# A change to a kernel

A Trainium2 kernel in Tile for eight cores. Each change is traced through the code before it is run; then its result is given, and at the end why.

## The inputs

From the reference program:

~~~python
D_MODEL = 1024
BATCH = 1
SEQ = 1024
DEPTH = 1
HEAD_DIM = 64
ATTN_HEADS = 8
ATTN_KV_HEADS = 2
ATTN_GROUP = ATTN_HEADS // ATTN_KV_HEADS
RET_HEADS = 8
ATTN_WIDTH = ATTN_HEADS * HEAD_DIM
KV_WIDTH = ATTN_KV_HEADS * HEAD_DIM
RET_WIDTH = RET_HEADS * HEAD_DIM
MIX_WIDTH = ATTN_WIDTH + RET_WIDTH
IN_PROJ = ATTN_WIDTH + 2 * KV_WIDTH + 4 * RET_WIDTH
WINDOW = 128
BLOCK = 128
RET_CHUNK = 128
ROPE_THETA = 10000.0
D_FF = -(-8 * D_MODEL // (3 * 256)) * 256
EPS = 1e-6
NEG_INF = -1e30
kernel_name = "hymba_swa_retention_encoder_block"
_drawn_inputs = setup_float32
def setup_float32(seed: int = 0) -> dict:
    key = jax.random.key(0)
    ks = jax.random.split(key, 16)
    f32 = jnp.float32
    nrm = lambda k, shape, fan_in: jax.random.normal(k, shape, f32) * fan_in ** -0.5
    base_decay = np.log(1.0 - 2.0 ** (-5.0 - np.arange(RET_HEADS))).astype(np.float32)
    base_decay = jnp.asarray(base_decay)[None, :]
    return {
        "x": jax.random.normal(ks[0], (BATCH, SEQ, D_MODEL), f32),
        "attn_norm_w": 1.0 + 0.02 * jax.random.normal(ks[1], (DEPTH, D_MODEL), f32),
        "w_in": nrm(ks[2], (DEPTH, D_MODEL, IN_PROJ), D_MODEL),
        "q_norm_w": 1.0 + 0.02 * jax.random.normal(ks[3], (DEPTH, HEAD_DIM), f32),
        "k_norm_w": 1.0 + 0.02 * jax.random.normal(ks[4], (DEPTH, HEAD_DIM), f32),
        "attn_sink": 0.5 * jax.random.normal(ks[5], (DEPTH, ATTN_HEADS), f32),
        "ret_log_decay_fwd": base_decay * (1.0 + 0.05 * jax.random.normal(ks[6], (DEPTH, RET_HEADS), f32)),
        "ret_log_decay_bwd": base_decay * (1.0 + 0.05 * jax.random.normal(ks[7], (DEPTH, RET_HEADS), f32)),
        "ret_norm_w": 1.0 + 0.02 * jax.random.normal(ks[8], (DEPTH, RET_WIDTH), f32),
        "w_out": nrm(ks[9], (DEPTH, MIX_WIDTH, D_MODEL), MIX_WIDTH),
        "ffn_norm_w": 1.0 + 0.02 * jax.random.normal(ks[10], (DEPTH, D_MODEL), f32),
        "w_gate": nrm(ks[11], (DEPTH, D_MODEL, D_FF), D_MODEL),
        "w_up": nrm(ks[12], (DEPTH, D_MODEL, D_FF), D_MODEL),
        "w_down": nrm(ks[13], (DEPTH, D_FF, D_MODEL), D_FF),
    }
def setup_float32(seed=0):
    import zlib
    import numpy as np
    out = dict(_drawn_inputs(seed))
    spreads = {}
    factors = {'attn_norm_w': 2.84,
     'q_norm_w': 8.0,
     'k_norm_w': 8.0,
     'attn_sink': 8.0,
     'ret_norm_w': 6.842,
     'ffn_norm_w': 4.222}
    for name, (base, spread) in spreads.items():
        noise = np.random.default_rng([zlib.crc32(name.encode()), seed]).standard_normal(out[name].shape)
        drawn = base * np.exp(spread * noise) if base else spread * noise
        out[name] = __import__('jax').numpy.asarray(drawn.astype(out[name].dtype))
    for name, factor in factors.items():
        out[name] = (out[name] * factor).astype(out[name].dtype)
    return out
def setup_inputs():
    return {k: jnp.asarray(v).astype(jnp.bfloat16) for k, v in setup_float32(0).items()}
~~~

## The kernel

This version passes the check below. Parts that the changes do not touch are left out, as marked.

~~~python
from contextlib import ExitStack
import numpy as np
import ml_dtypes
from concourse import bass, mybir
from concourse.libnrt import PhysicalAddress, get_dma_mask_from_physical, logical_to_physical_core_id
BF = mybir.dt.bfloat16
F32 = mybir.dt.float32
ALL = [list(range(8))]
ACTF = mybir.ActivationFunctionType
OP = mybir.AluOpType
AX = mybir.AxisListType
EPS = 1e-6
NEG = -1e30
def input_shard_spec():
    return {
        "x": (None, ("core_a", "core_b"), None),
        "w_gate": (None, None, "hbm"),
        "w_up": (None, None, "hbm"),
        "w_down": (None, "hbm", None),
    }
C_E1D, C_E2D, C_EX = 0, 128, 256
C_T = 384
C_ROPE = 420
C_MASK = C_ROPE + 512
C_N = C_MASK + 768
def _tables():
    bt = np.zeros((8, 128, C_N), np.float32)
    ft = np.zeros((8, 128, 2, 2, 64), np.float32)
# ... lines 29 to 54 stand in the diff
            bw = (qq - q - 1) if qq > q else None
            for r in range(128):
                if fwd_rows[r]:
                    if fw is None:
                        T3[r, 4 + k] = NEG
                    else:
                        T1[r, 4 + k] = 256 * fw
                else:
                    if bw is None:
                        T3[r, 4 + k] = NEG
# ... lines 65 to 73 stand in the diff
                ok = (np.abs(kp - qp) <= 128) & (kp >= 0) & (kp < 1024)
                s = C_MASK + tl * 384 + j * 128
                t[:, s:s + 128] = np.where(ok, 0.0, NEG)
            ang = (blk[tl] * 128 + i)[:, None] * inv[None, :]
            cs = np.concatenate([np.cos(ang), np.cos(ang)], -1)
            sn = np.concatenate([-np.sin(ang), np.sin(ang)], -1)
            ft[c, :, tl, 0] = cs; ft[c, :, tl, 1] = sn
            s = C_ROPE + tl * 256
            t[:, s:s + 64] = cs; t[:, s + 64:s + 128] = sn
            t[:, s + 128:s + 192] = cs * 0.125; t[:, s + 192:s + 256] = sn * 0.125
# ... lines 84 to 89 left out
def _send(cc, ph, rank, to, src, dst, sem):
    pa = PhysicalAddress.from_phys(ph[to])
    cc.remote_dma_fused([bass.RemoteDMATransfer(
        dma_engine_mask=_mask(ph, rank, to), srcs=[src],
        dsts=[bass.Dst(dst, rid=pa.rid, pnc=pa.pnc, write_sem=sem.sem)])])
def swap_with_sibling(tc, cc, r, dst, src):
    for arm in tc.SwitchCoreId([mybir.EngineType.Pool], n=256):
        rank, ph = _peers(arm)
        _send(cc, ph, rank, rank ^ 1, src, dst, r)
    cc.wait_inc(r, 16, acquire=[dst])
def gather_to_first(tc, cc, r, dst, src):
    for arm in tc.SwitchCoreId([mybir.EngineType.Pool], n=256):
        rank, ph = _peers(arm)
        _send(cc, ph, rank, 0, src, dst[:, rank, :], r)
        if rank == 0:
            cc.wait_inc(r, sum(bin(_mask(ph, k, 0)).count("1") for k in range(8)), acquire=[dst])
def all_gather(cc, r, dst, src):
    cc.remote_dma_broadcast_einops(dst, src, remote_sem=r, repeat="R p f -> S p R f")
    cc.wait_inc(r, 16, acquire=[dst])
def kernel(tc, ins, outs):
# ... lines 110 to 115 left out
    def after(a, b):
        tc.add_manual_dep(a.ins, b.ins.name, mybir.DependencyInfo(
            mybir.DependencyClass.Sync, mybir.DependencyReason.DATA), reason="load pacing")
    with tc.sbuf_pool(name="sb", bufs=1) as sb, tc.sbuf_pool(name="wk", bufs=2) as wk, \
            tc.psum_pool(name="ps", bufs=1) as ps, ExitStack() as stack:
        def mm(nm="mm"):
            return ps.tile([128, 512], F32, name="mm", tag="mm", bufs=6)
        def tp():
            return ps.tile([128, 1024], BF, name="tp", tag="tp", bufs=2)
        nrow = sb.tile([16, 128], BF, name="nrow")
        idn_t = sb.tile([128, 128], BF, name="idn")
        xx = sb.tile([128, 2, 1024], BF, name="xx")
# ... lines 128 to 135 left out
        qkw = sb.tile([128, 2, 64], BF, name="qkw")
        wq = sb.tile([128, 8, 512], BF, name="wq", tag="wq")
        wrg = sb.tile([128, 8, 256], BF, name="wrg", tag="wrg")
        rnw = sb.tile([128, 4, 64], BF, name="rnw")
        idn = idn_t[:]
        def ld(out, in_):
            nc.sync.dma_start(out=out, in_=in_)
        ld(xx[:, 0, :], x[0, 0:128, :])
        ld(idn_t[:], itab[:, :])
        ld(xx[:, 1, :], x[0, 128:256, :])
        ld(nrow[0:8, :], ins["attn_norm_w"][0].rearrange("(k p) -> k p", p=128))
        pid = nc.partition_id()
        par = pid % 2
        oth = 1 - par
        nc.scalar.dma_start(out=wak[:, :, 0:64], in_=w_in[:, :, bass.ds(512 + par * 64, 64)])
        nc.scalar.dma_start(out=wak[:, :, 64:128], in_=w_in[:, :, bass.ds(640 + par * 64, 64)])
        nc.scalar.preload_act_table_set("exp_and_others")
        tsrc = btab[bass.ds(pid, 1)].rearrange("o p c -> p (o c)")
        for i, k in enumerate((0, 4)):
            ld(wkv[:, k:k + 4, 0:256], w_in[:, k:k + 4, bass.ds(1280 + par * 256, 256)])
# ... lines 156 to 161 stand in the diff
                ld(tb[:, 0:C_MASK], tsrc[:, 0:C_MASK])
# ... lines 163 to 203 stand in the diff
            return wd
        mhalf = sb.tile([128, 16], F32, name="mhalf")
        nc.vector.memset(mhalf[:], -0.5)
        def rsqrt(dst, src, n):
            nc.gpsimd.tensor_tensor(out=dst, in0=src, in1=mhalf[:, 0:n], op=OP.pow)
        ex = sb.tile([128, 388], BF, name="ex")
        exf = sb.tile([128, 256], BF, name="exf")
# ... lines 211 to 219 stand in the diff
        wr = sb.tile([128, 2, 2, 2, 64], F32, name="wr")
        def rope_table(eng, i):
            for t in range(2):
                eng.tensor_tensor(out=wr[:, t, i, 0, :], in0=ff[:, t, 0, :], in1=qkw[:, i, :], op=OP.mult)
                eng.tensor_tensor(out=wr[:, t, i, 1, :].rearrange("p (a b) -> p a b", a=2),
                                  in0=ff[:, t, 1, :].rearrange("p (a b) -> p a b", a=2),
                                  in1=qkw[:, i, :].rearrange("p (a b) -> p a b", a=2)[:, ::-1, :], op=OP.mult)
        def warm(n):
            p_ = mm()
            for i in range(n):
                nc.tensor.matmul(p_[:], lhsT=zero[:, 0:128], rhs=zero[:], start=True, stop=True)
# ... lines 231 to 233 left out
        nw = sb.tile([128, 16], F32, name="nw")
# ... lines 235 to 240 left out
        def x_square(t):
            sq = wk.tile([128, 1024], BF, name="sq", bufs=1)
# ... lines 243 to 276 left out
        def proj(t, w, n):
            p_ = mm()
            for k in range(8):
                nc.tensor.matmul(p_[:, 0:n], lhsT=xT[t][:, k, :], rhs=w[:, k, 0:n], start=k == 0, stop=k == 7)
            return p_
# ... lines 282 to 292 left out
        for k0 in (0, 4):
# ... lines 294 to 299 left out
        ep2 = sb.tile([128, 2], F32, name="ep2")
        nc.vector.tensor_scalar_mul(ep2[:], ms[:], EPS)
        rx = [r2[:, t:t + 1] for t in range(2)]
        epsx = [ep2[:, t:t + 1] for t in range(2)]
# ... lines 304 to 306 left out
        for t in range(2):
            sq = wk.tile([128, 64], F32, name="ksq")
            nc.scalar.activation(sq[:], pak[t][:, 0:64], ACTF.Square, accum_out=kss[:, t:t + 1])
        for t in range(2):
            nc.scalar.activation(ex[:, 256 + 66 * t:320 + 66 * t], pak[t][:, 64:128], ACTF.Copy, scale=rx[t])
        for t in range(2):
            nc.vector.tensor_scalar(out=kms[:, t:t + 1], in0=kss[:, t:t + 1], scalar1=1.0 / 64, scalar2=epsx[t], op0=OP.mult, op1=OP.add)
        fk = sb.tile([128, 2], F32, name="fk")
        rsqrt(fk[:], kms[:], 2)
        for t in range(2):
            t1, t2 = rope(pak[t][:, 0:64].unsqueeze(1), wr[:, t, 1, 0, :], wr[:, t, 1, 1, :], 1, F32, "ak")
            k_ = wk.tile([128, 64], F32, name="ks")
            nc.vector.tensor_tensor(out=k_[:], in0=t1[:, 0, :], in1=t2[:, 0, :], op=OP.add)
            ks.append(k_)
# ... lines 321 to 334 stand in the diff
            krv = sb.tile([128, 2, 4, 64], BF, name=f"krv{t}")
            nc.scalar.activation(krv[:], pkv[t][:].rearrange("p (a h d) -> p a h d", a=2, h=4), ACTF.Copy, scale=rx[t])
            c = C_ROPE + t * 256 + 128
            t1, t2 = rope(krv[:, 0], tb[:, c:c + 64], tb[:, c + 64:c + 128], 4, BF, "rk")
            k2 = sb.tile([128, 4, 64], BF, name=f"rk{t}")
            nc.vector.tensor_tensor(out=k2[:], in0=t1[:], in1=t2[:], op=OP.add)
            kz = sb.tile([128, 4, 2, 64], BF, name=f"kz{t}")
            for a, eng in ((1, nc.gpsimd), (0, nc.vector)):
                eng.tensor_tensor(out=kz[:, :, a, :], in0=k2[:], in1=g9[:, a, :].unsqueeze(2).to_broadcast([128, 4, 64]), op=OP.mult)
            for h in (2 * t, 2 * t + 1):
# ... lines 345 to 357 stand in the diff
        nc.vector.tensor_tensor(out=f1[:], in0=kvp[:, 0], in1=bc(3), op=OP.mult)
        nc.vector.tensor_tensor(out=f2[:], in0=kvp[:, 1], in1=bc(4), op=OP.mult)
        nc.vector.tensor_tensor(out=h4(exf[:]), in0=f1[:], in1=f2[:], op=OP.add)
# ... lines 361 to 373 stand in the diff
        qss = sb.tile([128, 2, 4], F32, name="qss")
        qms = sb.tile([128, 2, 4], F32, name="qms")
        st = []
        for t in range(2):
            av = h4(pq[t][:, 0:256])
            qr = wk.tile([128, 4, 64], BF, name="qr")
            for h in range(4):
                sq = wk.tile([128, 64], F32, name="qsq")
                nc.scalar.activation(sq[:], av[:, h], ACTF.Square, accum_out=qss[:, t, h:h + 1])
            nc.scalar.activation(qr[:], h4(pq[t][:, 256:512]), ACTF.Copy, scale=rx[t])
            if t == 0:
                nc.scalar.activation(DT[:], ea[:], ACTF.Exp)
                nc.scalar.activation(kv[:], kvp[:], ACTF.Copy)
# ... lines 387 to 393 stand in the diff
            c = C_ROPE + t * 256
            t1, t2 = rope(qr[:], tb[:, c:c + 64], tb[:, c + 64:c + 128], 4, BF, "rq")
            qd = wk.tile([128, 4, 2, 64], BF, name="qd")
            nc.vector.tensor_tensor(out=qd[:], in0=t1[:].unsqueeze(2).to_broadcast([128, 4, 2, 64]),
                                    in1=t2[:].unsqueeze(2).to_broadcast([128, 4, 2, 64]), op=OP.add)
            st.append((qa, qd))
        pend = []
        def gate(t):
            z = wk.tile([128, 256], BF, name="rgz")
            th = wk.tile([128, 256], BF, name="rgt")
            nc.scalar.activation(th[:], prg[t][:, 0:256], ACTF.Tanh, scale=hr2[:, t:t + 1])
            nc.scalar.activation(z[:], prg[t][:, 0:256], ACTF.Copy, scale=hr2[:, t:t + 1])
            pend.append((z, th))
        def gate_pool(t):
            z, th = pend[t]
            zw = wk.tile([128, 256], BF, name="rgw")
            nc.gpsimd.tensor_tensor(out=zw[:], in0=z[:], in1=rnw[:].rearrange("p a b -> p (a b)"), op=OP.mult)
            s_ = sb.tile([128, 4, 64], BF, name=f"sg{t}")
# ... lines 412 to 415 left out
        def q_transposes(t):
            qa, qd = st[t]
            pt = tp()
            for j in range(2):
                nc.tensor.transpose(pt[:, j * 128:(j + 1) * 128], qa[:, 2 * j:2 * j + 2, :].rearrange("p a d -> p (a d)"), idn)
            big = sb.tile([128, 8, 128], BF, name=f"qkT{t}", tag=f"qkT{t}")
            nc.scalar.activation(big[:, 0:2, :], pt[:, 0:256].rearrange("p (k n) -> p k n", k=2), ACTF.Copy)
            for j in range(2):
                nc.tensor.transpose(pt[:, 256 + j * 128:384 + j * 128], rk[t][:, 2 * j:2 * j + 2, :].rearrange("p a d -> p (a d)"), idn)
            for h in range(4):
                nc.tensor.transpose(pt[:, 512 + h * 128:640 + h * 128], qd[:, h, :, :].rearrange("p a d -> p (a d)"), idn)
            nc.scalar.activation(big[:, 2:8, :], pt[:, 256:1024].rearrange("p (k n) -> p k n", k=6), ACTF.Copy)
            aqT.append(big[:, 0:2, :]); rkT.append(big[:, 2:4, :]); rqT.append(big[:, 4:8, :])
        prg.append(proj(0, wrg, 256))
# ... lines 430 to 449 stand in the diff
            for h in range(4):
                nc.tensor.matmul(s2[h % 2][:, (h // 2) * 128:(h // 2) * 128 + 128], lhsT=rkT[t][rows(h), h // 2, :], rhs=rqT[t][rows(h), h, :], start=True, stop=True)
            sd = sb.tile([128, 4, 128], BF, name=f"sd{t}")
            for a in range(2):
                nc.vector.tensor_tensor(out=sd[:].rearrange("p (j a) n -> p a j n", a=2)[:, a], in0=h4(s2[a][:])[:, 0:2],
                                        in1=DT[:].rearrange("p (j a) n -> p a j n", a=2)[:, a], op=OP.mult)
            return sd
        def qk_local(t):
            s4 = [mm() for h in range(4)]
            for h in range(4):
                nc.tensor.matmul(s4[h][:, 0:256], lhsT=aqT[t][rows(h), h // 2, :], rhs=ex[rows(h), 0:256], start=True, stop=True)
            return s4
        def qk_halo(t, s4):
            for h in range(4):
                nc.tensor.matmul(s4[h][:, 256:384], lhsT=aqT[t][rows(h), h // 2, :], rhs=halo[t][rows(h), 0:128], start=True, stop=True)
        rin = sb.tile([128, 4, 64], F32, name="rin")
        for k in range(1, 4):
            src = agf[:, bass.ds((pid + 2 * k) % 8, 1), :].rearrange("p o (h d) -> p (o h) d", h=4)
            if k == 1:
                nc.gpsimd.tensor_tensor(out=rin[:], in0=src, in1=bc(5), op=OP.mult)
            else:
                tmp = wk.tile([128, 4, 64], F32, name="rtmp", tag="f256", bufs=4)
                nc.gpsimd.tensor_tensor(out=tmp[:], in0=src, in1=bc(4 + k), op=OP.mult)
                nc.gpsimd.tensor_tensor(out=rin[:], in0=rin[:], in1=tmp[:], op=OP.add)
        grin = sb.tile([128, 4, 64], F32, name="grin")
        gin = nc.gpsimd.tensor_tensor(out=grin[:], in0=rin[:], in1=bc(2), op=OP.mult)
        St = [sb.tile([128, 4, 64], BF, name=f"St{t}") for t in range(2)]
# ... lines 477 to 487 stand in the diff
            msk, mraw = st
            cm = C_MASK + t * 384
            for h in hs:
                mk = wk.tile([128, 384], F32, name="mk", tag="mk", bufs=6)
                nc.vector.tensor_tensor_reduce(out=mk[:], in0=s4[h][:, 0:384], in1=tb[:, cm:cm + 384], scale=sc[t][:, h:h + 1], scalar=NEG,
                                               op0=OP.add, op1=OP.max, accum_out=mraw[:, h:h + 1])
                msk.append(mk)
            return st
        def attn_shift(t, mraw):
            nm_ = sb.tile([128, 4], F32, name=f"nm{t}")
            nc.vector.scalar_tensor_tensor(out=nm_[:], in0=mraw[:], scalar=-1.0, in1=nsink[:], op0=OP.mult, op1=OP.min)
            es = sb.tile([128, 4], F32, name=f"es{t}")
            nc.vector.tensor_tensor(out=es[:], in0=nm_[:], in1=nsink[:], op=OP.subtract)
            return nm_, es
        def attn_exp(t, st, dve):
# ... lines 503 to 529 left out
        def attn_out(t, st, y):
            op_, es = st
            ov = op_[:, 0:260].rearrange("p (h d) -> p h d", h=4)
            den = sb.tile([128, 4], F32, name=f"den{t}")
            nc.vector.tensor_tensor(out=den[:], in0=ov[:, :, 64], in1=es[:], op=OP.add)
            rd = sb.tile([128, 4], F32, name=f"rd{t}")
            nc.vector.reciprocal(rd[:], den[:])
            nc.vector.tensor_tensor(out=y[:, 0:4, :], in0=ov[:, :, 0:64], in1=rd[:].unsqueeze(2).to_broadcast([128, 4, 64]), op=OP.mult)
        def ret_mm(t):
            o_ = mm()
            for h in range(4):
                nc.tensor.matmul(o_[:, h * 64:h * 64 + 64], lhsT=sds[t][:, h, :], rhs=rv[t][:, h, :], start=True, stop=False)
                nc.tensor.matmul(o_[:, h * 64:h * 64 + 64], lhsT=qxi[t][:, h, :], rhs=St[t][:, h, :], start=False, stop=True)
            return o_
        def ret_sq(t, o_):
            sq = wk.tile([128, 4, 64], F32, name="osq", tag="f256", bufs=4)
            nc.scalar.activation(sq[:], h4(o_[:, 0:256]), ACTF.Square)
            return sq
        def ret_norm2(items):
            oss = sb.tile([128, 2, 4], F32, name="oss")
            rr = sb.tile([128, 2, 4], F32, name="rr")
            for t, o_, sq in items:
                nc.vector.tensor_reduce(out=oss[:, t], in_=sq[:], axis=AX.X, op=OP.add)
            nc.vector.tensor_scalar(out=oss[:], in0=oss[:], scalar1=1.0 / 64, scalar2=EPS, op0=OP.mult, op1=OP.add)
            nc.gpsimd.tensor_tensor(out=rr[:], in0=oss[:], in1=mhalf[:, 0:8].rearrange("p (a b) -> p a b", a=2), op=OP.pow)
            def rest():
              res = {}
              for t, o_, sq in items:
                og = wk.tile([128, 4, 64], F32, name="og", tag="f256", bufs=4)
                nc.vector.tensor_tensor(out=og[:], in0=h4(o_[:, 0:256]), in1=sg[t][:], op=OP.mult)
                res[t] = (og, rr[:, t])
              return res
            return rest
        def ret_out(t, st, y):
            og, rr = st
            nc.vector.tensor_tensor(out=y[:, 4:8, :], in0=og[:], in1=rr.unsqueeze(2).to_broadcast([128, 4, 64]), op=OP.mult)
        ys = [sb.tile([128, 8, 64], BF, name=f"y{t}") for t in range(2)]
        yTs = [sb.tile([128, 4, 128], BF, name=f"yT{t}") for t in range(2)]
        def y_tr(t, part, eng):
            pt = tp()
            for c in range(2):
                nc.tensor.transpose(pt[:, c * 128:(c + 1) * 128], ys[t][:, 4 * part + 2 * c:4 * part + 2 * c + 2, :].rearrange("p a d -> p (a d)"), idn)
            pv = pt[:, 0:256].rearrange("p (c n) -> p c n", c=2)
            dst = yTs[t][:, 2 * part:2 * part + 2, :]
            if eng:
# ... lines 575 to 655 stand in the diff
        for i, (a, b) in enumerate(PIECES):
            if i % 2 == 0:
                gp = sb.tile([128, 2, 8, 256], BF, name=f"gat{i}", tag=f"wo{i // 2}")
            gats.append(gp[:, i % 2])
            drs.append(sb.tile([128, b - a], BF, name=f"drecv{i}"))
            dss.append(sb.tile([128, b - a], BF, name=f"dsib{i}"))
        for g in gats:
# ... lines 663 to 715 stand in the diff
        sib_part(1)
        own_part(0)
        sib_part(2)
        own_part(1)
        sib_part(3)
        own_part(2)
        own_part(3)
        stack.pop_all().close()
~~~

## The check

Each version is built for the chip and then run in the instruction-level simulator with its race detector on. The run must end, and the outputs must be finite and agree with the reference within bounds. A version can fail by a data race, a semaphore race, a deadlock, NaN or inf, wrong values, a read of memory that it has not written, or a refusal by the build. The simulator fills memory that was never written with NaN and refuses most reads of bytes that still belong to an earlier tile. Tile gives a tile its slot at its first write; tiles of one tag take their slots in the order in which the code first writes them, while other ready work may be reordered; a deadlock over slots is found when the kernel is built.

## Change 1, to the kernel above

~~~diff
--- before.py
+++ after.py
@@ -29,26 +29,22 @@
     i = np.arange(128)
     inv = 10000.0 ** (-np.arange(0, 64, 2) / 64.0)
     for c in range(8):
-        q, p = c // 2, c % 2
-        blk = [c, c ^ 1, None]
+        q = c // 2
+        blk = [2 * q, 2 * q + 1]
         m, n = i[:, None], i[None, :]
         t = bt[c]
         t[:, C_E1D:C_E1D + 128] = np.maximum(n - m, 0)
         t[:, C_E2D:C_E2D + 128] = np.maximum(m - n, 0)
-        fwd_rows = (i < 64) == (p == 0)
+        fwd_rows = i < 64
         t[:, C_EX:C_EX + 128] = np.where(fwd_rows[:, None], n + 1, 128 - n)
         t[:, C_T + 27] = fwd_rows
         t[:, C_T + 28] = ~fwd_rows
         T1 = np.zeros((128, 9)); T2 = np.zeros((128, 9)); T3 = np.zeros((128, 9))
-        for a in range(2):
-            if (a == 0) == (p == 0):
-                T1[:, a] = 127 - i
-            else:
-                T2[:, a] = i
-        isA = i < 64
+        T1[:, 0] = 127 - i
+        T2[:, 1] = i
         T1[:, 2] = np.where(fwd_rows, 128, 0); T2[:, 2] = np.where(fwd_rows, 0, 128)
-        T1[:, 3] = np.where(isA & fwd_rows, 128, 0); T2[:, 3] = np.where(isA & ~fwd_rows, 128, 0)
-        T1[:, 4] = np.where(~isA & fwd_rows, 128, 0); T2[:, 4] = np.where(~isA & ~fwd_rows, 128, 0)
+        T1[:, 3] = np.where(fwd_rows, 128, 0)
+        T2[:, 4] = np.where(fwd_rows, 0, 128)
         for k in range(1, 4):
             qq = (q + k) % 4
             fw = (q - 1 - qq) if qq < q else None
@@ -65,9 +61,9 @@
                     else:
                         T2[r, 4 + k] = 256 * bw
         t[:, C_T:C_T + 9] = T1; t[:, C_T + 9:C_T + 18] = T2; t[:, C_T + 18:C_T + 27] = T3
-        halo = [c - 1 if p == 0 else c + 1, c + 2 if p == 0 else c - 2]
+        halo = [2 * q - 1, 2 * q + 2]
         for tl in range(2):
-            kb = [c, c ^ 1, halo[tl]]
+            kb = [2 * q, 2 * q + 1, halo[tl]]
             for j, b in enumerate(kb):
                 kp = b * 128 + n
                 qp = blk[tl] * 128 + m
@@ -156,6 +152,7 @@
             ld(wkv[:, k:k + 4, 256:512], w_in[:, k:k + 4, bass.ds(1792 + par * 256, 256)])
             if i == 0:
                 ld(ff[:].rearrange("p a b c -> p (a b c)"), ftab[bass.ds(pid, 1)].rearrange("o p c -> p (o c)"))
+                ld(qkw[:, 0, :], ins["q_norm_w"][0:1, :].to_broadcast([128, 64]))
                 ld(qkw[:, 1, :], ins["k_norm_w"][0:1, :].to_broadcast([128, 64]))
                 ld(dec[:, 0, :], ins["ret_log_decay_fwd"][0:1, bass.ds(par * 4, 4)].to_broadcast([128, 4]))
                 ld(dec[:, 1, :], ins["ret_log_decay_bwd"][0:1, bass.ds(par * 4, 4)].to_broadcast([128, 4]))
@@ -163,41 +160,42 @@
         for k in (0, 4):
             ld(wq[:, k:k + 4, 0:256], w_in[:, k:k + 4, bass.ds(par * 256, 256)])
             ld(wq[:, k:k + 4, 256:512], w_in[:, k:k + 4, bass.ds(768 + par * 256, 256)])
-        ld(qkw[:, 0, :], ins["q_norm_w"][0:1, :].to_broadcast([128, 64]))
         ld(wrg[:], w_in[:, :, bass.ds(2304 + par * 256, 256)])
         ld(tb[:, C_MASK:C_N], tsrc[:, C_MASK:C_N])
         ld(dec[:, 2, :], ins["attn_sink"][0:1, bass.ds(par * 4, 4)].to_broadcast([128, 4]))
         ld(rnw[:].rearrange("p a b -> p (a b)"), ins["ret_norm_w"][0:1, bass.ds(par * 256, 256)].to_broadcast([128, 256]))
         ld(nrow[8:16, :], ins["ffn_norm_w"][0].rearrange("(k p) -> k p", p=128))
-        xsel = [xx[:, bass.ds(par, 1), :], xx[:, bass.ds(oth, 1), :]]
-        xsel = [a.rearrange("p o f -> p (o f)") for a in xsel]
+        xsel = [xx[:, 0, :], xx[:, 1, :]]
         w_out = ins["w_out"][0]
         wo = [sb.tile([128, 4, 1024], BF, name=f"wo{i}", tag=f"wo{i}") for i in range(2)]
         wg = sb.tile([128, 8, 1408], BF, name="wg")
         wu = sb.tile([128, 8, 1408], BF, name="wu")
+        paced = []
+        def pace(a, dep):
+            after(a, dep)
+            if len(paced) >= 2:
+                after(a, paced[-2])
+            paced.append(a)
         def load_wo(dep):
-            last = None
             for i, pr in enumerate((par, oth)):
                 for hf in range(2):
-                    last = nc.sync.dma_start(out=wo[i][:, 2 * hf:2 * hf + 2, :],
-                                             in_=w_out[bass.ds(512 * hf + pr * 256, 256), :].rearrange("(c p) f -> p c f", p=128))
-                    after(last, dep)
-            return last
+                    pace(nc.sync.dma_start(out=wo[i][:, 2 * hf:2 * hf + 2, :],
+                                           in_=w_out[bass.ds(512 * hf + pr * 256, 256), :].rearrange("(c p) f -> p c f", p=128)), dep)
         GU = [(0, 3), (3, 6), (6, 9), (9, 11)]
         def load_gu(i, dep):
             a, b = GU[i]
-            for w, nm in ((wg, "w_gate"), (wu, "w_up")):
-                for k in (0, 4):
-                    last = nc.sync.dma_start(out=w[:, k:k + 4, a * 128:b * 128],
-                                             in_=ins[nm][0].rearrange("(k p) c -> p k c", p=128)[:, k:k + 4, a * 128:b * 128])
-                    after(last, dep)
-            return last
+            for k in (0, 4):
+                for w, nm in ((wg, "w_gate"), (wu, "w_up")):
+                    pace(nc.sync.dma_start(out=w[:, k:k + 4, a * 128:b * 128],
+                                           in_=ins[nm][0].rearrange("(k p) c -> p k c", p=128)[:, k:k + 4, a * 128:b * 128]), dep)
         def load_wd(dep):
             wd = [None] * 11
             j = 0
             for tag, n in (("wkv", 4), ("wak", 1), ("wq", 4), ("wrg", 2)):
                 w = sb.tile([128, n, 1024], BF, name="wd" + tag, tag=tag)
-                after(nc.sync.dma_start(out=w[:], in_=ins["w_down"][0, j * 128:(j + n) * 128, :].rearrange("(k p) c -> p k c", p=128)), dep)
+                for a in range(0, n, 2):
+                    b = min(n, a + 2)
+                    pace(nc.sync.dma_start(out=w[:, a:b, :], in_=ins["w_down"][0, (j + a) * 128:(j + b) * 128, :].rearrange("(k p) c -> p k c", p=128)), dep)
                 for i in range(n):
                     wd[j + i] = w[:, i, :]
                 j += n
@@ -211,9 +209,9 @@
         agk = sb.tile([128, 8, 388], BF, name="agk", tag="agk")
         agf = sb.tile([128, 8, 256], BF, name="agf")
         nc.gpsimd.memset(ex[:, 256:388], 1.0)
-        yTr = sb.tile([128, 4, 128], BF, name="yTr")
+        yTr = [sb.tile([128, 4, 128], BF, name=f"yTr{t}") for t in range(2)]
         mT = sb.tile([128, 2, 8, 128], BF, name="mT")
-        cc = stack.enter_context(tc.collective(replica_groups=ALL, sems=4, shared_outs=[agk[:], agf[:], yTr[:], mT[:, 1]]))
+        cc = stack.enter_context(tc.collective(replica_groups=ALL, sems=4, shared_outs=[agk[:], agf[:], yTr[0][:], yTr[1][:]]))
         stack.enter_context(tc.manual_schedule(engines={mybir.EngineType.PE, mybir.EngineType.DVE, mybir.EngineType.Activation, mybir.EngineType.Pool}))
         bc = lambda i: g9[:, i, :].unsqueeze(2).to_broadcast([128, 4, 64])
         h4 = lambda a: a.rearrange("p (h d) -> p h d", h=4)
@@ -321,14 +319,11 @@
         nc.scalar.activation(g9[:], e9[:], ACTF.Exp)
         for h in range(4):
             ea_ops(h)
-        kps = tp()
+        kds = []
         for t in range(2):
             kd = wk.tile([128, 2, 64], BF, name="kd")
             nc.vector.tensor_scalar(out=kd[:], in0=ks[t][:].unsqueeze(1).to_broadcast([128, 2, 64]), scalar1=fk[:, t:t + 1], scalar2=None, op0=OP.mult)
-            nc.tensor.transpose(kps[:, t * 128:(t + 1) * 128], kd[:].rearrange("p a d -> p (a d)"), idn)
-        nc.vector.tensor_copy(ex[:, 0:256], kps[:, 0:256])
-        all_gather(cc, cc.sems[0], agk[:], ex[:])
-        rope_table(nc.gpsimd, 0)
+            kds.append(kd)
         rk, rv, kzs = [], [], []
         pq = []
         for t in range(2):
@@ -345,13 +340,16 @@
                 nc.scalar.activation(XI[:, h, :], tb[:, C_EX:C_EX + 128], ACTF.Exp, scale=lr[:, 0, h:h + 1])
             rk.append(k2); rv.append(krv[:, 1]); kzs.append(kz)
         pq.append(proj(0, wq, 512))
+        kps = tp()
+        for t in range(2):
+            nc.tensor.transpose(kps[:, t * 128:(t + 1) * 128], kds[t][:].rearrange("p a d -> p (a d)"), idn)
+        pq.append(proj(1, wq, 512))
         kvp = ps.tile([128, 2, 4, 64], F32, name="kvp", tag="mm", bufs=6)
         def kv_state(t):
             for h in range(4):
                 nc.tensor.matmul(kvp[:, t, h, :], lhsT=kzs[t][:, h, :, :].rearrange("p a d -> p (a d)"), rhs=rv[t][:, h, :], start=True, stop=True)
         kv_state(0)
         kv_state(1)
-        pq.append(proj(1, wq, 512))
         f1 = sb.tile([128, 4, 64], F32, name="f1")
         f2 = sb.tile([128, 4, 64], F32, name="f2")
         kv = sb.tile([128, 2, 4, 64], F32, name="kv")
@@ -361,13 +359,17 @@
         all_gather(cc, cc.sems[3], agf[:], exf[:])
         prg = []
         halo = [None, None]
-        slots = [(pid + 14 - par * 4) % 8, (pid + 2 + par * 4) % 8]
-        for t in (1, 0):
+        slots = [(pid + 6) % 8, (pid + 2) % 8]
+        for t in range(2):
             o = 1 - t
             hk = sb.tile([128, 194], BF, name=f"halo{t}")
             hc = nc.gpsimd.tensor_copy(hk[:, 0:128], agk[:, bass.ds(slots[t], 1), o * 128:(o + 1) * 128].rearrange("p o c -> p (o c)"))
             nc.gpsimd.tensor_copy(hk[:, 128:194], agk[:, bass.ds(slots[t], 1), 256 + o * 66:322 + o * 66].rearrange("p o c -> p (o c)"))
             halo[t] = hk
+        load_wo(hc)
+        load_gu(0, hc)
+        ep64 = sb.tile([128, 2], F32, name="ep64")
+        nc.vector.tensor_scalar_mul(ep64[:], ep2[:], 64.0)
         hr2 = sb.tile([128, 2], F32, name="hr2")
         nc.vector.tensor_scalar_mul(hr2[:], r2[:], 0.5)
         aqT, rqT, rkT, qxi, sc, sg = [], [], [], [None, None], [], []
@@ -387,7 +389,7 @@
             t1, t2 = rope(av, wr[:, t, 0, 0, :], wr[:, t, 0, 1, :], 4, F32, "aq")
             qa = wk.tile([128, 4, 64], BF, name="qa")
             nc.vector.tensor_tensor(out=qa[:], in0=t1[:], in1=t2[:], op=OP.add)
-            nc.vector.tensor_scalar(out=qms[:, t], in0=qss[:, t], scalar1=1.0 / 64, scalar2=epsx[t], op0=OP.mult, op1=OP.add)
+            nc.vector.tensor_scalar(out=qms[:, t], in0=qss[:, t], scalar1=1.0, scalar2=ep64[:, t:t + 1], op0=OP.mult, op1=OP.add)
             fq = sb.tile([128, 4], F32, name=f"fq{t}")
             rsqrt(fq[:], qms[:, t], 4)
             sc.append(fq)
@@ -430,20 +432,13 @@
         q_transposes(0)
         prg.append(proj(1, wrg, 256))
         gate(0)
+        gate(1)
         q_transposes(1)
-        gate(1)
-        nrp = tp()
-        nc.tensor.transpose(nrp[:, 0:16], nrow[:], idn[0:16, 0:16])
-        nc.vector.tensor_copy(nw[:, 8:16], nrp[:, 8:16])
         nc.vector.tensor_scalar_mul(nsink[:], dec[:, 2, :], -1.0)
         def mk_qxi(t):
             qx = sb.tile([128, 4, 128], BF, name=f"qxi{t}")
             nc.vector.tensor_tensor(out=qx[:], in0=rqT[t], in1=XI[:], op=OP.mult)
             qxi[t] = qx
-        def mk_sc(t):
-            s_ = sb.tile([128, 4], F32, name=f"sc{t}")
-            nc.vector.tensor_scalar_mul(s_[:], sc[t][:], 0.125)
-            sc[t] = s_
         rows = lambda h: slice((h % 2) * 64, (h % 2) * 64 + 64)
         def ret_scores(t):
             s2 = [mm(), mm()]
@@ -477,11 +472,6 @@
         A, B = slice(0, 64), slice(64, 128)
         gate_pool(0)
         gate_pool(1)
-        load_wo(gin)
-        load_gu(0, gin)
-        mk_sc(0)
-        mk_sc(1)
-        s4a = qk_local(1)
         def attn_max(t, s4, hs, st=None):
             if st is None:
                 st = ([], sb.tile([128, 4], F32, name=f"mraw{t}"))
@@ -575,81 +565,143 @@
                 nc.scalar.activation(dst, pv, ACTF.Copy)
             else:
                 nc.vector.tensor_copy(dst, pv)
-        qk_halo(1, s4a)
+        hb = sb.tile([128, 2, 1024], BF, name="hb")
+        hs = sb.tile([128, 2, 4], F32, name="hs")
+        hm = sb.tile([128, 2], F32, name="hm")
+        hr = sb.tile([128, 2], F32, name="hrs")
+        actT = sb.tile([128, 11, 2, 128], BF, name="actT")
+        def ret_norm(t, o_, sq):
+            oss = sb.tile([128, 4], F32, name=f"oss{t}")
+            rr = sb.tile([128, 4], F32, name=f"rr{t}")
+            nc.vector.tensor_reduce(out=oss[:], in_=sq[:], axis=AX.X, op=OP.add)
+            nc.vector.tensor_scalar(out=oss[:], in0=oss[:], scalar1=1.0 / 64, scalar2=EPS, op0=OP.mult, op1=OP.add)
+            rsqrt(rr[:], oss[:], 4)
+            return rr
+        def ret_gate(t, o_):
+            og = wk.tile([128, 4, 64], F32, name="og", tag="f256", bufs=4)
+            nc.vector.tensor_tensor(out=og[:], in0=h4(o_[:, 0:256]), in1=sg[t][:], op=OP.mult)
+            return og
+        def state_in(t):
+            R, O = (A, B) if t == 0 else (B, A)
+            nc.scalar.activation(St[t][R], rin[R], ACTF.Copy)
+            nc.vector.tensor_tensor(out=St[t][O], in0=grin[O], in1=kv[O, 1 - t], op=OP.add)
+        def out_proj(t, hp, recv):
+            for f in range(2):
+                for c in range(4):
+                    src, wi = (yTr[t], 1) if recv else (yTs[t], 0)
+                    nc.tensor.matmul(hp[f][:], lhsT=src[:, c, :], rhs=wo[wi][:, c, f * 512:(f + 1) * 512],
+                                     start=not recv and c == 0, stop=recv and c == 3)
+        def h_sum(t, hp):
+            for i, (a, b) in enumerate(((0, 256), (256, 512), (512, 768), (768, 1024))):
+                nc.vector.tensor_tensor(out=hb[:, t, a:b], in0=hp[a // 512][:, a % 512:a % 512 + b - a], in1=xsel[t][:, a:b], op=OP.add)
+                sq = wk.tile([128, 1024], BF, name="sq", bufs=1)
+                nc.scalar.activation(sq[:, a:b], hb[:, t, a:b], ACTF.Square, accum_out=hs[:, t, i:i + 1])
+            nc.vector.tensor_reduce(out=hm[:, t:t + 1], in_=hs[:, t], axis=AX.X, op=OP.add)
+            nc.vector.tensor_scalar(out=hm[:, t:t + 1], in0=hm[:, t:t + 1], scalar1=1.0 / 1024, scalar2=EPS, op0=OP.mult, op1=OP.add)
+            rsqrt(hr[:, t:t + 1], hm[:, t:t + 1], 1)
+            dg = sb.tile([128, 128], BF, name=f"dg{t}")
+            nc.vector.tensor_scalar(out=dg[:], in0=idn, scalar1=hr[:, t:t + 1], scalar2=None, op0=OP.mult)
+            return dg
+        def h_transpose(t, dg):
+            for ks_, eng in (((5, 6, 7), 1), ((0, 1, 2), 0), ((3, 4), 0)):
+                pm = mm()
+                n, k0 = len(ks_), ks_[0]
+                for i, k in enumerate(ks_):
+                    nc.tensor.matmul(pm[:, i * 128:(i + 1) * 128], lhsT=hb[:, t, k * 128:(k + 1) * 128], rhs=dg[:], start=True, stop=True)
+                if eng:
+                    for i, k in enumerate(ks_):
+                        nc.scalar.activation(mT[:, t, k, :], pm[:, i * 128:(i + 1) * 128], ACTF.Copy, scale=nw[:, 8 + k:9 + k])
+                else:
+                    nc.vector.tensor_tensor(out=mT[:, t, k0:k0 + n, :], in0=pm[:, 0:n * 128].rearrange("p (k n) -> p k n", k=n),
+                                            in1=nw[:, 8 + k0:8 + k0 + n].unsqueeze(2).to_broadcast([128, n, 128]), op=OP.mult)
+        def ffn_mm(t, js):
+            p_ = mm()
+            for i, j in enumerate(js):
+                for g, w in enumerate((wg, wu)):
+                    for k in range(8):
+                        last = nc.tensor.matmul(p_[:, (2 * g + i) * 128:(2 * g + i) * 128 + 128], lhsT=w[:, k, j * 128:(j + 1) * 128],
+                                                rhs=mT[:, t, k, :], start=k == 0, stop=k == 7)
+            return p_, js, last
+        def ffn_act(t, st):
+            p_, js, _ = st
+            n = len(js) * 128
+            th = wk.tile([128, 256], F32, name="th")
+            nc.scalar.activation(th[:, 0:n], p_[:, 0:n], ACTF.Tanh, scale=0.5)
+            ga = wk.tile([128, 256], F32, name="ga")
+            nc.vector.scalar_tensor_tensor(out=ga[:, 0:n], in0=th[:, 0:n], scalar=1.0, in1=p_[:, 0:n], op0=OP.add, op1=OP.mult)
+            nc.vector.scalar_tensor_tensor(out=actT[:, js[0]:js[0] + len(js), t, :], in0=ga[:, 0:n].rearrange("p (j n) -> p j n", n=128), scalar=0.5,
+                                           in1=p_[:, 256:256 + n].rearrange("p (j n) -> p j n", n=128), op0=OP.mult, op1=OP.mult)
+        JS = [(0, 1), (2, 3), (4, 5), (6, 7), (8, 9), (10,)]
         sds = [None, None]
+        s4a = qk_local(0)
+        qk_halo(0, s4a)
+        a0 = attn_max(0, s4a, range(4))
+        sh0 = attn_shift(0, a0[1])
         sds[0] = ret_scores(0)
         mk_qxi(0)
-        a1 = attn_max(1, s4a, range(4))
+        at0 = attn_exp(0, (a0[0],) + sh0, (0, 1, 0, 1))
+        state_in(0)
+        s4b = qk_local(1)
+        qk_halo(1, s4b)
+        o0 = ret_mm(0)
+        sq0 = ret_sq(0, o0)
+        a1 = attn_max(1, s4b, range(2))
+        rr0 = ret_norm(0, o0, sq0)
+        at0()
+        og0 = ret_gate(0, o0)
+        attn_out(0, at0.res, ys[0])
+        y_tr(0, 0, 1)
+        ret_out(0, (og0, rr0), ys[0])
+        y_tr(0, 1, 0)
+        swap_with_sibling(tc, cc, cc.sems[1], yTr[0][:], yTs[0][:])
+        hp0 = [mm(), mm()]
+        out_proj(0, hp0, False)
+        attn_max(1, s4b, range(2, 4), a1)
         sh1 = attn_shift(1, a1[1])
+        at1 = attn_exp(1, (a1[0],) + sh1, (0, 1, 0, 1))
         sds[1] = ret_scores(1)
-        s4b = qk_local(0)
-        qk_halo(0, s4b)
-        at1 = attn_exp(1, (a1[0],) + sh1, (0, 1, 0, 1))
-        nc.scalar.activation(St[1][B], rin[B], ACTF.Copy)
-        nc.scalar.activation(St[0][A], rin[A], ACTF.Copy)
         mk_qxi(1)
-        nc.vector.tensor_tensor(out=St[1][A], in0=grin[A], in1=kv[A, 0], op=OP.add)
-        nc.vector.tensor_tensor(out=St[0][B], in0=grin[B], in1=kv[B, 1], op=OP.add)
-        a0 = attn_max(0, s4b, range(2))
+        out_proj(0, hp0, True)
+        state_in(1)
+        dg0 = h_sum(0, hp0)
         o1 = ret_mm(1)
-        o0 = ret_mm(0)
         sq1 = ret_sq(1, o1)
-        sq0 = ret_sq(0, o0)
-        rn = ret_norm2([(1, o1, sq1), (0, o0, sq0)])
-        attn_max(0, s4b, range(2, 4), a0)
-        sh0 = attn_shift(0, a0[1])
+        rr1 = ret_norm(1, o1, sq1)
+        nrp = tp()
+        nc.tensor.transpose(nrp[:, 0:16], nrow[:], idn[0:16, 0:16])
+        nc.vector.tensor_copy(nw[:, 8:16], nrp[:, 8:16])
+        h_transpose(0, dg0)
         at1()
-        at0 = attn_exp(0, (a0[0],) + sh0, (1, 0, 1, 0))
-        rn = rn()
+        fa = ffn_mm(0, JS[0])
+        load_gu(1, fa[2])
+        load_gu(2, fa[2])
+        load_gu(3, fa[2])
+        wd = load_wd(fa[2])
+        og1 = ret_gate(1, o1)
         attn_out(1, at1.res, ys[1])
+        ret_out(1, (og1, rr1), ys[1])
+        ffn_act(0, fa)
         y_tr(1, 0, 1)
-        ret_out(1, rn[1], ys[1])
         y_tr(1, 1, 0)
-        swap_with_sibling(tc, cc, cc.sems[1], yTr[:], yTs[1][:])
-        at0()
-        ret_out(0, rn[0], ys[0])
-        y_tr(0, 1, 0)
-        attn_out(0, at0.res, ys[0])
-        hp = [mm(), mm()]
-        order = [(yTr, 1, c) for c in range(4)] + [(yTs[0], 0, c) for c in (2, 3, 0, 1)]
-        for part in (order[:4], order[4:]):
-            for f in range(2):
-                for i, (src, wi, c) in enumerate(part):
-                    last = nc.tensor.matmul(hp[f][:], lhsT=src[:, c, :], rhs=wo[wi][:, c, f * 512:(f + 1) * 512],
-                                            start=wi == 1 and i == 0, stop=wi == 0 and i == 3)
-                    if wi == 1 and f == 0 and i == 0:
-                        load_gu(1, last)
-            if part[0][1] == 1:
-                y_tr(0, 0, 1)
-        h_ = sb.tile([128, 1024], F32, name="h")
-        hb = sb.tile([128, 1024], BF, name="hb", tag="qkT1")
-        hs = sb.tile([128, 4], F32, name="hs")
-        for i, (a, b) in enumerate(((0, 256), (256, 512), (512, 768), (768, 1024))):
-            nc.vector.tensor_tensor(out=hb[:, a:b], in0=hp[a // 512][:, a % 512:a % 512 + b - a], in1=xsel[0][:, a:b], op=OP.add)
-            sq = wk.tile([128, 1024], BF, name="sq", bufs=1)
-            nc.scalar.activation(sq[:, a:b], hb[:, a:b], ACTF.Square, accum_out=hs[:, i:i + 1])
-        hm = sb.tile([128, 1], F32, name="hm")
-        nc.vector.tensor_reduce(out=hm[:], in_=hs[:], axis=AX.X, op=OP.add)
-        nc.vector.tensor_scalar(out=hm[:], in0=hm[:], scalar1=1.0 / 1024, scalar2=EPS, op0=OP.mult, op1=OP.add)
-        hr = sb.tile([128, 1], F32, name="hrs")
-        rsqrt(hr[:], hm[:], 1)
-        dg = sb.tile([128, 128], BF, name="dg")
-        nc.vector.tensor_scalar(out=dg[:], in0=idn, scalar1=hr[:], scalar2=None, op0=OP.mult)
-        for ks_, eng in (((5, 6, 7), 1), ((0, 1, 2), 0), ((3, 4), 0)):
-            pm = mm()
-            n, k0 = len(ks_), ks_[0]
-            for i, k in enumerate(ks_):
-                nc.tensor.matmul(pm[:, i * 128:(i + 1) * 128], lhsT=hb[:, k * 128:(k + 1) * 128], rhs=dg[:], start=True, stop=True)
-            if eng:
-                for i, k in enumerate(ks_):
-                    nc.scalar.activation(mT[:, 0, k, :], pm[:, i * 128:(i + 1) * 128], ACTF.Copy, scale=nw[:, 8 + k:9 + k])
-            else:
-                nc.vector.tensor_tensor(out=mT[:, 0, k0:k0 + n, :], in0=pm[:, 0:n * 128].rearrange("p (k n) -> p k n", k=n),
-                                        in1=nw[:, 8 + k0:8 + k0 + n].unsqueeze(2).to_broadcast([128, n, 128]), op=OP.mult)
-        swap_with_sibling(tc, cc, cc.sems[2], mT[:, 1], mT[:, 0])
-        for f in range(2):
-            sl = slice(f * 512, (f + 1) * 512)
-            nc.vector.tensor_tensor(out=h_[:, sl], in0=hp[f][:], in1=xsel[0][:, sl], op=OP.add)
+        swap_with_sibling(tc, cc, cc.sems[2], yTr[1][:], yTs[1][:])
+        fa = ffn_mm(0, JS[1])
+        ffn_act(0, fa)
+        hp1 = [mm(), mm()]
+        out_proj(1, hp1, False)
+        fa = ffn_mm(0, JS[2])
+        ffn_act(0, fa)
+        out_proj(1, hp1, True)
+        fa = ffn_mm(0, JS[3])
+        dg1 = h_sum(1, hp1)
+        ffn_act(0, fa)
+        fa = ffn_mm(0, JS[4])
+        ffn_act(0, fa)
+        h_transpose(1, dg1)
+        fa = ffn_mm(0, JS[5])
+        ffn_act(0, fa)
+        for js in JS:
+            fa = ffn_mm(1, js)
+            ffn_act(1, fa)
         stack.pop_all().close()
         PIECES = [(0, 256), (256, 512), (512, 768), (768, 1024)]
         gats, drs, dss = [], [], []
@@ -663,53 +715,26 @@
             nc.gpsimd.memset(g, 0.0)
         cc = stack.enter_context(tc.collective(replica_groups=ALL, sems=8, shared_outs=gats + [g[:] for g in drs]))
         stack.enter_context(tc.manual_schedule(engines={mybir.EngineType.PE, mybir.EngineType.DVE, mybir.EngineType.Activation, mybir.EngineType.Pool}))
-        actT = sb.tile([128, 11, 256], BF, name="actT", tag="agk")
-        def gu(p_, j, t):
-            cs = slice(0, 256) if t is None else slice(t * 128, t * 128 + 128)
-            last = None
-            for i, w in enumerate((wg, wu)):
-                for k in range(8):
-                    last = nc.tensor.matmul(p_[:, i * 256 + cs.start:i * 256 + cs.stop], lhsT=w[:, k, j * 128:(j + 1) * 128],
-                                            rhs=mT[:, :, k, :] if t is None else mT[:, t, k, :], start=k == 0, stop=k == 7)
-            return last
-        first = [mm() for j in range(3)]
-        for j in range(3):
-            gu(first[j], j, 0)
-        for j in range(11):
-            if j < 3:
-                p_ = first[j]
-                last = gu(p_, j, 1)
-            else:
-                p_ = mm()
-                gu(p_, j, None)
-            if j == 0:
-                load_gu(2, last)
-                load_gu(3, last)
-                wd = load_wd(last)
-            th = wk.tile([128, 256], F32, name="th")
-            nc.scalar.activation(th[:], p_[:, 0:256], ACTF.Tanh, scale=0.5)
-            ga = wk.tile([128, 256], F32, name="ga")
-            nc.vector.scalar_tensor_tensor(out=ga[:], in0=th[:], scalar=1.0, in1=p_[:, 0:256], op0=OP.add, op1=OP.mult)
-            nc.vector.scalar_tensor_tensor(out=actT[:, j, :], in0=ga[:], scalar=0.5, in1=p_[:, 256:512], op0=OP.mult, op1=OP.mult)
         fo = out[0].rearrange("(r p) f -> p r f", p=128)
         def down(i, t):
             a, b = PIECES[i]
             p_ = mm()
             for j in range(11):
-                nc.tensor.matmul(p_[:, 0:b - a], lhsT=actT[:, j, t * 128:t * 128 + 128], rhs=wd[j][:, a:b], start=j == 0, stop=j == 10)
+                nc.tensor.matmul(p_[:, 0:b - a], lhsT=actT[:, j, bass.ds(t, 1), :].rearrange("p o n -> p (o n)"), rhs=wd[j][:, a:b], start=j == 0, stop=j == 10)
             return p_
         def sib_part(i):
             a, b = PIECES[i]
-            p_ = down(i, 1)
+            p_ = down(i, oth)
             nc.scalar.activation(dss[i][:], p_[:, 0:b - a], ACTF.Copy)
             swap_with_sibling(tc, cc, cc.sems[i], drs[i][:], dss[i][:])
         def own_part(i):
             a, b = PIECES[i]
             sl = slice(a, b)
-            p_ = down(i, 0)
-            nc.vector.tensor_tensor(out=h_[:, sl], in0=h_[:, sl], in1=drs[i][:], op=OP.add)
+            p_ = down(i, par)
+            hd = wk.tile([128, 256], F32, name="th")
+            nc.vector.tensor_tensor(out=hd[:], in0=hb[:, bass.ds(par, 1), sl].rearrange("p o f -> p (o f)"), in1=drs[i][:], op=OP.add)
             fin = sb.tile([128, b - a], BF, name=f"fin{i}")
-            done = nc.vector.tensor_tensor(out=fin[:], in0=p_[:, 0:b - a], in1=h_[:, sl], op=OP.add)
+            done = nc.vector.tensor_tensor(out=fin[:], in0=p_[:, 0:b - a], in1=hd[:], op=OP.add)
             gather_to_first(tc, cc, cc.sems[4 + i], gats[i], fin[:])
             after(nc.sync.dma_start(out=fo[:, :, sl], in_=gats[i]), done)
         sib_part(0)
~~~

### Trace

1. Hunks in order.
- `_tables`: `blk`, `fwd_rows`, `T1`–`T3`, `halo` and `kb` become functions of the pair q only; `bt`/`ft` keep their shapes.
- Loads: the `qkw[:, 0, :]` load moves ahead of the `wq` loads; `xsel` becomes `xx[:, 0/1, :]`; `pace` adds dependencies to the weight loads; `load_wd` splits into pieces of up to two rows.
- `yTr` becomes two tiles; `shared_outs` drops `mT[:, 1]` and gains the second `yTr`.
- Key block: `kps`, its transposes, its copy to `ex[:, 0:256]`, the `all_gather` into `agk` on `cc.sems[0]` and `rope_table(nc.gpsimd, 0)` are removed; `kds` collects `kd`.
- After `pq.append(proj(0, wq, 512))`: `kps`, two transposes and `proj(1)` are added; the later `proj(1)` goes.
- Halo: new `slots`, ascending t, `load_wo(hc)`, `load_gu(0, hc)`, `ep64`.
- `qms` scale changes; `mk_sc` goes; gate order changes.
- The tail is rewritten per token tile: `hb`, `hs`, `hm`, `hr`, `actT`, `ffn_mm`, `out_proj`; the second phase keeps only the down projection, with `bass.ds(par/oth, 1)`.

2. Tables, with core 3: q=1, so `blk` is [2, 3] and `halo` is [1, 4]. Tile 0 is block 2, whose missing neighbour is 1; tile 1 is block 3, whose missing neighbour is 4. `slots` for pid 3 are (3+6)%8=1 and (3+2)%8=5. Slot 1 of the gather may look wrong beside block 1 if slots hold cores, since each core now holds a whole pair. Core 1 holds blocks 0 and 1, and `o = 1 - t` = 1 selects block 1: right. Core 5 holds 4 and 5, and o=0 selects block 4: right, with the same parity and therefore the same heads. Core 0 takes slot 6, an edge its mask removes because `kp` is negative. The arithmetic agrees.

3. `ep64` and `sc`: before, fq was (ss/64 + e)^-0.5 and was multiplied by 0.125. Now it is (ss + 64e)^-0.5, equal to 0.125·(ss/64+e)^-0.5. The removed `mk_sc` is accounted for. `epsx` comes from `ep2`, of which `ep64` is 64 times.

4. `load_wd`: for n=4 the pieces are 0:2 and 2:4; for n=1, 0:1; for n=2, 0:2. All 11 rows are loaded. `pace` links each load to the one two earlier, always backwards, so its edges form no cycle among themselves.

5. Key block. Question: who now writes `ex[:, 0:256]`? The removed line `nc.vector.tensor_copy(ex[:, 0:256], kps[:, 0:256])` was the writer. The remaining printed writers of `ex` are `nc.gpsimd.memset(ex[:, 256:388], 1.0)` and the `ACTF.Copy` into `ex[:, 256 + 66 * t:320 + 66 * t]`; for t=0 that is 256:320 and for t=1 322:386. Neither touches 0:256. The added lines allocate `kps = tp()` and run `nc.tensor.transpose(kps[:, t * 128:(t + 1) * 128], kds[t]...)` for t=0 and 1, then go to `proj(1, wq, 512)`. No copy out of `kps` follows in that hunk, in the three unchanged lines after it (`f1`, `f2`, `exf`), or in the halo hunk. `kps` is a local PSUM result with no printed reader.

6. Question: could a changed line lie in a gap? The hunk's removed and added lines change the count by -3 at the key block and +3 at the projection, and the marked gaps lie outside them as unchanged text. A left-out passage identical in both versions could not use `kps`, which is now created at a later place, unless it came after it; the text between `kps` and the first read is printed or in the diff apart from interiors of the gate definitions.

7. Readers of `ex[:, 0:256]`: `qk_local` uses `rhs=ex[rows(h), 0:256]`. For h=0, rows 0:64; for h=1, 64:128; all four heads of `qk_local(0)` read all 256 columns, never written. That puts unwritten bytes into `s4[h][:, 0:256]`, and `attn_max` then reads them.

8. `agk`. The removed `all_gather(cc, cc.sems[0], agk[:], ex[:])` was both the writer of the tile and, through `cc.wait_inc(r, 16, acquire=[dst])`, the wait its readers rested on. The remaining gather is `all_gather(cc, cc.sems[3], agf[:], exf[:])`, into another tile. `halo0` still executes `nc.gpsimd.tensor_copy(hk[:, 0:128], agk[:, bass.ds(slots[t], 1), o * 128:(o + 1) * 128]...)` on GpSimd, reading 128 unwritten columns, and the second copy reads 256 + 66·o onward, unwritten as well. On core 0 with t=0 this is slot 6, columns 128:256. No increment on `cc.sems[0]` is left and no printed wait on it either, so this is not a hang.

9. `wr`. `rope_table(nc.gpsimd, 0)` is removed too, although the `q_norm_w` load was moved earlier, apparently for an earlier call. No added line calls it with i=0. The query loop reads `wr[:, t, 0, 0, :]`. The left-out lines before the key rope must hold the i=1 call; whether they also hold an i=0 call is not printed. This one is left open, and the other two do not depend on it.

10. Remaining places, briefly. `out_proj(0, hp0, False)` starts with c=0 only in the local pass, and `recv` stops at c=3: one group per bank, `hp[f]` being a whole 2 KiB bank. That matches the Trainium skill's rule that the first matmul of a group clears the written bits of the bank.
`ffn_mm` puts gate pieces at 0 and 128 and up pieces at 256 and 384, with consecutive groups that each finish before the next starts, so cleared bits cost no partial sum. For `JS[5]`, n=128 and `p_[:, 256:384]` holds the up piece: consistent.
`swap_with_sibling` now uses sems 1 and 2 on separate `yTr` tiles, one 16-count wait each.
`hd` reuses the name `th` of equal shape and dtype.
`hb[:, bass.ds(par, 1), sl]` is the residual for this core's own block: written by `h_sum` for both t.

11. Weighing. The unwritten `agk` is read by the first halo copy and unwritten `ex[:, 0:256]` by the first local score matmul. Both happen on every core and every schedule, with no dependence on timing; the halo copy stands earlier. NaN in the scores could follow only if that read were let through. The possible `wr` read would be of the same kind. The forecast is a read of memory that was never written, found at or before the first halo copy.

Verdict before the run: it reads memory that it has not written, or goes out of bounds (chance of passing: 3 in 100).

### Result

The version read memory that it had not written, or went out of bounds.

~~~text
concourse.bass_interp.WorkerFailure: Worker process crashed during simulation: 1 (exit code 1), 2 (exit code 1), 3 (exit code 1), 4 (exit code 1), 5 (exit code 1), 6 (exit code 1), 7 (exit code 1), 8 (exit code 1)
Worker 1 raised RuntimeError: Attempt to read data for sbuf tensor wr_169 (id: 31) accessed memory that's uninitialized
(The other workers' errors are in this exception's `raised`, and on stderr.)
~~~

## Why change 1 failed

Another version passed the same check. Against the failing version:

~~~diff
--- before.py
+++ after.py
@@ -326,7 +326,7 @@
             kds.append(kd)
         rk, rv, kzs = [], [], []
         pq = []
-        for t in range(2):
+        def ret_keys(t):
             krv = sb.tile([128, 2, 4, 64], BF, name=f"krv{t}")
             nc.scalar.activation(krv[:], pkv[t][:].rearrange("p (a h d) -> p a h d", a=2, h=4), ACTF.Copy, scale=rx[t])
             c = C_ROPE + t * 256 + 128
@@ -339,10 +339,15 @@
             for h in (2 * t, 2 * t + 1):
                 nc.scalar.activation(XI[:, h, :], tb[:, C_EX:C_EX + 128], ACTF.Exp, scale=lr[:, 0, h:h + 1])
             rk.append(k2); rv.append(krv[:, 1]); kzs.append(kz)
+        ret_keys(0)
         pq.append(proj(0, wq, 512))
         kps = tp()
         for t in range(2):
             nc.tensor.transpose(kps[:, t * 128:(t + 1) * 128], kds[t][:].rearrange("p a d -> p (a d)"), idn)
+        nc.vector.tensor_copy(ex[:, 0:256], kps[:, 0:256])
+        rope_table(nc.gpsimd, 0)
+        all_gather(cc, cc.sems[0], agk[:], ex[:])
+        ret_keys(1)
         pq.append(proj(1, wq, 512))
         kvp = ps.tile([128, 2, 4, 64], F32, name="kvp", tag="mm", bufs=6)
         def kv_state(t):
~~~

The message names the SBUF tensor `wr_169`, read uninitialized. `wr` is written only by `rope_table`, which fills `wr[:, t, i, ...]` for one `i`. Change 1 deleted `rope_table(nc.gpsimd, 0)`. That call was the writer of the i=0 halves: on the evidence of the message, no left-out line makes it. The key rope reads `wr[:, t, 1, ...]`. The query loop reads `wr[:, t, 0, 0, :]` and `wr[:, t, 0, 1, :]` in `rope(av, ...)`, likely the reported access, since the message names only the tensor. `wr` comes from a `bufs=1` pool, and nothing printed writes those bytes first.

The same deletion took `nc.vector.tensor_copy(ex[:, 0:256], kps[:, 0:256])` and the `all_gather` into `agk`. Their readers, `qk_local` and the halo copies, stayed. Why the `wr` read surfaced before these is not shown; worker 1's error is the only one printed.

The deciding rule, from the check's description and the message, is that most reads of memory never written, this one of `wr` included, are refused. The repair puts all three lines back before the readers, which cures the missing data; the `ret_keys` split is reordering. A chip would be harmed: by the code, queries would be multiplied by arbitrary bytes instead of the q-norm rope table (not run).

The trace in hindsight. The forecast was right, but the fault it ranked first, the `agk` halo copy, is not the one reported. Step 9 had the reported one, "`wr[:, t, 0, 0, :]`", and left it open because it rested on left-out lines; the result settles that no i=0 write precedes the read. Steps 5 to 8 found real missing writers from the same deletion, and the passing version restores the copy to `ex` and the gather. Step 8's "No increment on `cc.sems[0]` is left and no printed wait on it either" is true of the first collective, which it is about; `sib_part(0)` later passes `cc.sems[0]` of the second `tc.collective`. Step 11's "the halo copy stands earlier" compares `agk` with `ex` only and leaves `wr` as "possible". Its "found at or before the first halo copy" is not borne out by the order of the code: the printed i=0 reads of `wr` stand after the halo copies.

To carry over. When a move deletes a run of lines, look for each deleted call again under its own name and arguments, and match every index it wrote (here i=0 of `wr`) with the reads that remain.
